# A change to a kernel

A Trainium2 kernel in raw Bass. Each change is traced through the code before it is run; then its result is given, and at the end why.

## The inputs

From the reference program:

~~~python
D_MODEL = 1024
BATCH = 1
SEQ = 1024
DEPTH = 1
N_HEADS = 8
N_KV_HEADS = 2
HEAD_DIM = 64
ATTN_WIDTH = N_HEADS * HEAD_DIM
CONV_CH = D_MODEL - ATTN_WIDTH
N_IDX_HEADS = 8
IDX_DIM = 64
TOPK_MAX = 256
CONV_K = 31
D_FF = 4 * D_MODEL
ROPE_THETA = 500000.0
Q_BLOCK = 128
EPS = 1e-6
SPLITS = (ATTN_WIDTH, N_KV_HEADS * HEAD_DIM, N_KV_HEADS * HEAD_DIM,
          N_IDX_HEADS * IDX_DIM, IDX_DIM, N_IDX_HEADS, 2 * CONV_CH)
D_IN = ATTN_WIDTH + 4 * N_KV_HEADS * HEAD_DIM // 2 + N_IDX_HEADS * IDX_DIM + IDX_DIM + N_IDX_HEADS + 2 * CONV_CH
CHUNK = 64
MIX_WIDTH = D_MODEL
POOL_WIDTH = D_MODEL // 2
POOL_GROUPS = 4
POOL_GROUP_DIM = POOL_WIDTH // POOL_GROUPS
POOL_WINDOWS = (2, 4, 8, 16)
GDN_WIDTH = MIX_WIDTH - POOL_WIDTH
GDN_HEADS = 4
GDN_HEAD_DIM = GDN_WIDTH // GDN_HEADS
CONV_WIDTH = 4
D_FF_2 = 4 * D_MODEL
IN_WIDTH = POOL_WIDTH + 4 * GDN_WIDTH + 2 * GDN_HEADS
_drawn_inputs = setup_inputs
def setup_inputs(seed=0):
    out = dict(first_inputs(seed))
    for name, value in second_inputs(seed + 1).items():
        if name != "x":
            out[name + "_2"] = value
    return out
def setup_inputs(seed=0):
    import zlib
    import numpy as np
    out = dict(_drawn_inputs(seed))
    spreads = {}
    factors = {'b_ada': 3.071,
     'g_mix': 8.0,
     'conv_b': 30.944,
     'conv_norm_g': 23.09,
     'conv_norm_b': 43.07,
     'g_mlp': 5.419,
     'norm_mix_2': 3.5,
     'gdn_norm_2': 22.654,
     'norm_mlp_2': 11.621,
     'norm_final_2': 7.854,
     'pool_scale_2': 3.428}
    for name, (base, spread) in spreads.items():
        noise = np.random.default_rng([zlib.crc32(name.encode()), seed]).standard_normal(out[name].shape)
        drawn = base * np.exp(spread * noise) if base else spread * noise
        out[name] = __import__('jax').numpy.asarray(drawn.astype(out[name].dtype))
    for name, factor in factors.items():
        out[name] = (out[name] * factor).astype(out[name].dtype)
    return out
~~~

## The kernel

This version passes the check below. Parts that the changes do not touch are left out, as marked.

~~~python
from contextlib import ExitStack
import numpy as np
import concourse.bass as bass
from concourse import mybir
ALU = mybir.AluOpType
ACT = mybir.ActivationFunctionType
AX = mybir.AxisListType
F32 = mybir.dt.float32
F32R = mybir.dt.float32r
I32 = mybir.dt.int32
P = 128
S = 1024
D = 1024
NT = S // P
NK = D // P
HALF = 512
DFF = 4 * D
EPS = 1e-6
NH, NKV, HD = 8, 2, 64
# ... lines 20 to 22 left out
ROT = HD // 4
HROT = ROT // 2
# ... lines 25 to 39 left out
IDX_TILES = [t for t in range(NT) if (t + 1) * P > TOPK]
# ... lines 41 to 45 left out
VEC = {}
# ... lines 47 to 50 left out
    VEC[_name] = (_n, _n + _rows)
    _n += _rows
NVEC = _n
def build(nc, a, out):
    with ExitStack() as ctx:
        sems = {}
        def sem(name):
            if name not in sems:
                sems[name] = ctx.enter_context(nc.semaphore(name))
            return sems[name]
        BASE = 16512
        AX_, ARAW, AWHI, AWLO, AH, AU, AC = (BASE + 1024 * n for n in (0, 32, 48, 64, 80, 144, 176))
        def at(name, shape, dt, offset):
            return nc.alloc_sbuf_tensor_at(name, shape, dt, offset=offset).ap()
        K1 = 1024
        x = at("x", [P, NT, D], F32, AX_)
        raw = at("raw", [P, 4, 1024], F32, ARAW)
        w_hi = at("w_hi", [P, 4, 1024], F32R, AWHI)
        w_lo = at("w_lo", [P, 4, 1024], F32R, AWLO)
        h_hi = at("h_hi", [P, NK, S], F32R, AH)
        h_lo = at("h_lo", [P, NK, S], F32R, AH + 32 * K1)
        xn = at("xn", [P, NT, D], F32, AU)
        h_f = at("h_f", [P, NK, S], F32, AH + 32 * K1)
# ... lines 74 to 107 left out
        ident = small("ident", [P, P])
        ones = small("ones", [P, P])
        vec = small("vec", [P, P])
        cw = small("cw", [P, P])
        cw2 = small("cw2", [P, TAPS * 12])
        mod = small("mod", [P, 6 * NK])
        csil = small("csil", [P, NK])
        eps = small("eps", [P, 1])
        zero = small("zero", [P, 1])
        scl = small("scl", [P, 2, NK])
# ... lines 118 to 120 left out
        cosv = small("cosv", [P, NT, HROT])
# ... lines 122 to 144 left out
        AD = off[0]
        tmp2 = at("tmp2", [P, 2, HALF], F32, AD)
# ... lines 147 to 159 left out
        junk = at("junk", [P, 2, D], F32, AD + 4 * K1)
# ... lines 161 to 171 stand in the diff
        zc = at("zc", [P, GH, S], F32, AU + 16 * K1)
# ... lines 173 to 183 left out
        for i, base in enumerate((AH, AH + 32 * K1, AWHI)):
# ... lines 185 to 187 left out
        ps = nc.alloc_psum_tensor("ps", [P, 8, HALF], F32).ap()
        def v3(ap, n):
            return ap.rearrange("p (n m) -> p n m", n=n)
        def vcol(name, i=0):
            return vec[:, VEC[name][0] + i:VEC[name][0] + i + 1]
        def vcols(name):
            return vec[:, VEC[name][0]:VEC[name][1]]
        def kp(name):
# ... lines 196 to 203 stand in the diff
            if kind == "tm":
# ... lines 205 to 209 left out
            else:
                c0 = COL_CU + (j % 2) * CONV_CH + (j // 2) * P
                cu_slot[j] = len(used)
# ... lines 213 to 234 stand in the diff
        assert len(used) == W_FIRST
        raw_in = [sem(f"raw_in{r}") for r in range(4)]
# ... lines 237 to 255 left out
        PAIRED = [("x", 0), ("x", 1), ("z", 0), ("x", 2), ("z", 1), ("x", 3), ("z", 2), ("z", 3)]
# ... lines 257 to 263 stand in the diff
            ch_read.append({"pool": ("pool_u", c + 1), "qkv": ("taps", 3 * (c + 1)), "z": ("z_silu", c + 1)}[kind])
            ch_free.append({"pool": ("pm_out", c + 1), "qkv": ("l2_done", c + 1) if c < 2 * GH else ("conv_silu", c + 1),
# ... lines 266 to 268 left out
        SETS = 3
# ... lines 270 to 309 left out
        PER_CU = len(INDEX) // len(INDEX_CU)
# ... lines 311 to 321 left out
        LN_BANK = (1, 7)
# ... lines 323 to 331 stand in the diff
                n = NH * t + i
                MICRO.append(("scores", t, i))
                if 1 <= t < NT - 1 and i == 4:
                    MICRO.append(("split_q", t + 1, 0))
# ... lines 336 to 343 stand in the diff
                    MICRO.append(("wsplit", WSPLIT_SLOTS[n], 0))
                MICRO.append(("exp", t, i))
                MICRO += [(kind, half, 0) for kind, half in LN_SLOTS.get(n, [])]
                if n:
                    MICRO.append(("values",) + last)
                for ti, at_slots in TOPK_SLOTS.items():
# ... lines 350 to 357 stand in the diff
                if t and i == 1:
                    MICRO.append(("out", t - 1, 0))
# ... lines 360 to 368 left out
        for kind, t, i in MICRO:
            if kind == "scores":
                unit_of[kind, t, i] = len(units)
                units.append(("masked", NH * t + i + 1))
# ... lines 373 to 379 stand in the diff
                    tp_of[t, i, g] = len(tp_free)
                    n_out += 1
# ... lines 382 to 386 left out
            if kind == "out":
# ... lines 388 to 390 left out
                tp_count.append(n_full)
            if kind == "gate":
# ... lines 393 to 402 stand in the diff
        block = ctx.enter_context(nc.Block())
        @block.sync
        def _(sp):
            n = 0
# ... lines 407 to 413 stand in the diff
                with sp.Fori(0, GROUPS) as g:
                    for s in range(8):
                        sp.wait_ge(sem("split_done"), g * 8 + (freed0 + s - 3))
                        if s < 4:
                            dst = v3(raw[:, s, :], NK)
                            src = up[:, :, bass.ds(g * 512 + s * P, P)]
                        else:
                            j, kk = (s - 4) // 2, s % 2
                            dst = v3(raw[:, s - 4, :], 2)
                            src = down[:, :, bass.ds(g * 4 + 2 * kk, 2), j * HALF:(j + 1) * HALF].rearrange("l p k n -> (l p) k n")
                        sp.dma_start(dst, src).then_inc(raw_in[s % 4], 16)
# ... lines 425 to 439 left out
        def _(pool):
# ... lines 441 to 476 left out
            for n, (kind, _, (n1, n2)) in enumerate(slots):
# ... lines 478 to 496 left out
                if m == M_OUT:
# ... lines 498 to 501 left out
                                    ALU.subtract).then_inc(sem("pool_step"), 1)
# ... lines 503 to 510 stand in the diff
                                pool.wait_ge(sem("score_full"), unit_of["scores", t - 2, NH - 1] + 1)
                            g.tensor_tensor(q_hi[:, t % 2], qT[:, :, tok], zero.unsqueeze(2).to_broadcast([P, 4, P]),
                                            ALU.add).then_inc(sem("q_hi"), 1)
# ... lines 514 to 516 left out
                        if kind == "conv":
                            for d, (unit, tap, taps) in enumerate(DIAGS):
                                if t <= CONV_K * unit + tap < i:
# ... lines 520 to 524 left out
                                    for dst, col in zip((diag_hi, diag_lo), cols):
                                        g.tensor_tensor(dst[:, d % 2, 0:taps, :],
# ... lines 527 to 532 stand in the diff
                    split(m, n, n1 * n2)
                m += 1
            def mlp(k, n0, m0, before):
                def slot(g, s):
                    r = s % 4
                    pool.wait_ge(raw_in[r], g * 32 + (16 * (n0 // 4) + 16 * (s // 4 + 1)))
                    g_.tensor_tensor(w_hi[:, r, :], raw[:, r, :], zero.to_broadcast([P, 1024]),
                                     ALU.add).then_inc(sem("w_hi_done"), 1)
                    pool.wait_ge(sem("w_hi_done"), g * 8 + (m0 + s + 1))
# ... lines 542 to 640 left out
                        pool.wait_ge(prep_sem("mm", t), prep_count("mm", t, "turn"))
                        pool.wait_ge(prep_sem("pool", t), prep_count("pool", t, "t0"))
                    else:
                        pool.wait_ge(prep_sem("mm", t), prep_count("mm", t, f"z{l - 1}"))
# ... lines 645 to 651 left out
        def _(act):
# ... lines 653 to 668 left out
            s.activation(sinv, angt[:, 0], ACT.Sin).then_inc(sem("sines"), 1)
            s.activation(angt[:, 1], angt[:, 0], ACT.Sin, scale=0.5).then_inc(sem("sines"), 1)
# ... lines 671 to 683 left out
            def paired_stats(half, i, src_wait):
# ... lines 685 to 692 left out
                if PAIRED[i] == ("z", 3):
# ... lines 694 to 707 stand in the diff
                act.wait_ge(sem("norm_turned"), 2 * NK * k + u + 1)
# ... lines 709 to 717 stand in the diff
                s.activation(pr_qi[:, t, 0:IDX_N], ps[:, t, 0:IDX_N], ACT.Copy).then_inc(sem("tm_out0"), 1)
            for t in range(NT):
                act.wait_ge(sem("tm_full"), NT + t + 1)
                s.activation(pr_qi[:, t, IDX_N:NH * HD], ps[:, t, 0:KI_AT], ACT.Copy).then_inc(sem("tm_out1"), 1)
# ... lines 722 to 728 left out
            def turn(n0, hi, whole):
                for n in range(n0, n0 + 10):
                    act.wait_ge(sem("pr_tp"), n + 1)
                    s.activation(turned(n), ps[:, 4 + n % 4, :], ACT.Copy).then_inc(sem("pr_turned"), 1)
# ... lines 733 to 735 left out
            def relu_step(n):
# ... lines 737 to 741 left out
                s.activation(relu[:, n % 2, 0:w], ps[:, 4 + 2 * (n % 2):6 + 2 * (n % 2), :]
                             .rearrange("p a b -> p (a b)")[:, 0:w], ACT.Relu,
                             scale=HD ** -0.5).then_inc(sem("relu_done"), 1)
# ... lines 745 to 757 left out
            for t in range(NT):
# ... lines 759 to 761 left out
                s.activation(pr_q[:, t, :].rearrange("p (j h d) -> p h j d", h=2, d=HD),
                             ps[:, t, :].rearrange("p (h j d) -> p h j d", h=2, d=HD),
                             ACT.Copy).then_inc(sem("tm_outq"), 1)
            for t in range(NT):
                act.wait_ge(sem("tm_full"), 3 * NT + t + 1)
                s.activation(pr_k[:, t, :], ps[:, t, 0:P], ACT.Copy).then_inc(sem("tm_outk"), 1)
# ... lines 768 to 773 stand in the diff
                s.activation(glu_hi[:, NCC - 1 - c, :], glu[:, NCC - 1 - c, :], ACT.Copy).then_inc(sem("rounded"), 1)
            for kind, t, i in MICRO:
                w = (t + 1) * P
                cols = slice(t * HALF, (t + 1) * HALF)
                if kind == "turn":
                    n = NH * t + i
                    for g in range(t // 4 + 1):
# ... lines 781 to 785 left out
                        s.activation(probT[:, n % 2, 4 * g:4 * g + nb, :], ps[:, 4 + u % 2, 0:nb * P]
                                     .rearrange("p (b q) -> p b q", q=P), ACT.Copy).then_inc(sem("tp_out"), 1)
                if kind == "exp":
# ... lines 789 to 791 left out
                    if i == 0 and t >= 2:
# ... lines 793 to 798 stand in the diff
                    s.activation(h_hi[:, 0:4, t * P:(t + 1) * P], ps[:, 4 + u % 2, :].rearrange("p (c q) -> p c q", q=P),
                                 ACT.Copy).then_inc(sem("attn_hi"), 1)
                if kind == "conv":
                    for unit in range(2 * NCC):
                        if t < CONV_K * (unit + 1) <= i:
                            act.wait_ge(sem("tap_used"), CONV_K * (unit + 1))
                            c, half = unit % NCC, unit // NCC
                            s.activation(conv[:, c, half * HALF:(half + 1) * HALF], ps[:, 7, :], ACT.Identity,
                                         bias=vcol("conv_b", c)).then_inc(sem("conv_out"), 1)
# ... lines 808 to 813 left out
                if kind == "ln_scale":
# ... lines 815 to 817 left out
                    s.activation(tmp2[:, 1, :], ps[:, LN_BANK[t], :], ACT.Sqrt, scale=1.0 / CONV_CH,
                                 bias=eps).then_inc(sem("ln_sd"), 1)
# ... lines 820 to 829 left out
                    act.wait_ge(sem("gate_mm"), 2 * t + i + 1)
# ... lines 831 to 896 left out
            def aux_out(i):
# ... lines 898 to 903 left out
                if kind == "qkv" and c < 2 * GH:
                    act.wait_ge(sem("l2_mm"), c + 1)
                    s.activation(y, both, ACT.Sqrt, scale=float(GD) if c < GH else 1.0,
                                 bias=eps2 if c < GH else eps).then_inc(sem("l2_sd"), 1)
            for i in range(len(CH2) + 1):
                if i < len(CH2):
# ... lines 910 to 918 left out
                    if kind == "qkv":
                        s.activation(y, pair(i), ACT.Copy,
                                     scale=cw2[:, 3 * 12 + c:3 * 12 + c + 1]).then_inc(sem("tap0"), 1)
# ... lines 922 to 956 left out
                    act.wait_ge(prep_sem("mm", t), prep_count("mm", t, f"z{l}"))
# ... lines 958 to 961 left out
                    act.wait_ge(prep_sem("mm", t), prep_count("mm", t, "val"))
                    s.activation(b["val"], x1, ACT.Copy).then_inc(prep_sem("act", t), 1)
                    act.wait_ge(prep_sem("mm", t), prep_count("mm", t, "kct"))
# ... lines 965 to 993 left out
        def _(dve):
            v = nc.vector
            chain = [0]
            def link(ins):
                chain[0] += 1
                ins.then_inc(sem("dve_step"), 1)
                dve.wait_ge(sem("dve_step"), chain[0])
# ... lines 1001 to 1010 left out
            dve.wait_ge(sem("rows_in"), 16 * (len(VEC) + 3))
# ... lines 1012 to 1014 left out
            dve.wait_ge(sem("pool_mem"), 3 + HROT)
# ... lines 1016 to 1023 left out
            c3 = 2 * np.pi - c1 - c2
            for cc in (c1, c2, c3):
# ... lines 1026 to 1044 stand in the diff
                link(v.reciprocal(rs[:, ts], sd[:, ts]))
                link(v.tensor_scalar(ss[:, ts], ss[:, ts], EPS, D * EPS * EPS, ALU.mult, ALU.add))
                dve.wait_ge(sem("norm_ss"), paired_ss("z", 4 * half + 3))
                v.tensor_tensor(ss2[:, ts], ss2[:, ts], ss[:, ts], ALU.add).then_inc(sem("norm_v"), 1)
# ... lines 1049 to 1052 left out
            def norm_rest(k, u):
                c, half = u % NK, u // NK
                cols = slice(half * HALF, (half + 1) * HALF)
                dve.wait_ge(sem("norm_f"), 2 * NK * k + u + 1)
# ... lines 1057 to 1072 stand in the diff
                    v.tensor_copy(pr_ki[:, t, r * HD:(r + 1) * HD], ps[:, t, KI_AT:KI_AT + HD]).then_inc(sem("tm_out2"), 1)
                v.tensor_scalar(wi[:, t, :], ps[:, t, WI_AT:WI_AT + NH], NH ** -0.5, None,
# ... lines 1075 to 1150 left out
            rest(1, k_lo, kT, k_hi)
# ... lines 1152 to 1158 stand in the diff
                if kind == "scores":
                    bias = cmask[:, 2 * P - w:2 * P] if t < IDX_TILES[0] else score[t]
# ... lines 1161 to 1166 left out
                    v.tensor_tensor_reduce(prob[:, n % 2, 0:w],
                                           ps[:, 2 * (u % 2):2 * (u % 2) + 2, :]
                                           .rearrange("p a b -> p (a b)")[:, 0:w], bias, 1.0, -3.4e38,
                                           ALU.add, ALU.max, smax[:, h:h + 1]).then_inc(sem("masked"), 1)
# ... lines 1171 to 1185 left out
                if kind == "out":
                    u = tp_of[t, "o"]
                    dve.wait_ge(sem("attn_hi"), t + 1)
# ... lines 1189 to 1206 stand in the diff
                        v.scalar_tensor_tensor(conv[:, c, cols], ps[:, LN_BANK[t], :], -1.0 / CONV_CH, conv[:, c, cols],
                                               ALU.mult, ALU.add).then_inc(sem("ln_cent"), 1)
                if kind == "ln_scale":
# ... lines 1210 to 1214 left out
                    for c in range(NCC):
                        dve.wait_ge(sem("ln_scaled"), NCC * t + c + 1)
                        v.tensor_scalar(conv[:, c, cols], conv[:, c, cols], vcol("conv_norm_g", c),
                                        vcol("conv_norm_b", c), ALU.mult, ALU.add).then_inc(sem("ln_aff"), 1)
                if kind == "ln_silu":
                    for c in range(NCC):
# ... lines 1221 to 1233 stand in the diff
                        v.tensor_tensor(h_lo[:, 4 + c, cols], conv[:, c, cols], h_hi[:, 4 + c, cols].bitcast(F32),
                                        ALU.subtract).then_inc(sem("conv_lo"), 1)
            def mixed1(n):
# ... lines 1237 to 1245 left out
                v.tensor_tensor(tmp2[:, n % 2, :], ps[:, n % 8, :], gate1[:, cols], ALU.mult).then_inc(sem("gated"), 1)
                dve.wait_ge(sem("gated"), n + 1)
                v.tensor_tensor(x[:, t, cols], x[:, t, cols], tmp2[:, n % 2, :], ALU.add).then_inc(sem("x_mixed"), 1)
# ... lines 1249 to 1396 left out
                        dve.wait_ge(prep_sem("mm", t - SETS), prep_count("mm", t - SETS, "kct"))
                    v.tensor_tensor(b["z"], hb(tri), tb(gs["g"][:, t, :]), ALU.mult).then_inc(prep_sem("dve", t), 1)
                if kind == "head_a":
                    dve.wait_ge(prep_sem("mm", t), prep_count("mm", t, "gb"))
# ... lines 1401 to 1405 left out
                    dve.wait_ge(prep_sem("mm", t), prep_count("mm", t, "gram"))
# ... lines 1407 to 1411 left out
                    dve.wait_ge(prep_sem("mm", t), prep_count("mm", t, "kq"))
# ... lines 1413 to 1416 left out
                    dve.wait_ge(prep_sem("mm", t), prep_count("mm", t, "turn"))
                    v.tensor_tensor(b["u"], hb(ident), x1, ALU.subtract).then_inc(prep_sem("dve", t), 1)
                if kind == "level_tu":
                    dve.wait_ge(prep_sem("mm", t), prep_count("mm", t, f"u{l}"))
# ... lines 1421 to 1426 left out
                    dve.wait_ge(prep_sem("mm", t), prep_count("mm", t, "ktp"))
# ... lines 1428 to 1431 left out
                    dve.wait_ge(prep_sem("mm", t), prep_count("mm", t, "vtp"))
# ... lines 1433 to 1488 left out
        def _(pe):
            mm = nc.tensor.matmul
            pe.wait_ge(sem("ident_ready"), 2)
            pe.wait_ge(sem("rows_in"), 16 * (len(VEC) + 3))
            nc.tensor.transpose(ps[:, 0, 0:NVEC], rowsv[0:NVEC, 0, :], ident[0:NVEC, 0:NVEC])
            n = CONV_K * NCC
            nc.tensor.transpose(ps[:, 1, 0:n], rowsv[0:n, 1, :], ident[0:n, 0:n])
            n = TAPS * 12
# ... lines 1497 to 1511 stand in the diff
                    pe.wait_ge(sem("norm_xn"), NT * k + 4 * half + 4)
# ... lines 1513 to 1515 left out
                last.then_inc(sem("norm_turned"), 1)
            def turn_again(k, u0):
                for u in range(u0, u0 + 4):
                    pe.wait_ge(sem("norm_hi"), 2 * NK * k + u - 4 + 1)
                    norm_turn(k, u)
            def cm(m, half, bank, after, full, norm_k=None):
                r = m % 4
                cols = slice(half * HALF, (half + 1) * HALF)
                for k in range(NK):
                    if norm_k is not None:
                        pe.wait_ge(sem("norm_lo"), 2 * NK * norm_k + NK * half + k + 1)
# ... lines 1527 to 1534 left out
            def tm(m, t, k0, width, hi, lo, start, stop, bank=None):
# ... lines 1536 to 1538 left out
                for k in range(2):
                    wh, wl = (w[:, r, 0:2 * width].rearrange("p (k n) -> p k n", k=2)[:, k, :] for w in (w_hi, w_lo))
                    mm(o, hi[:, k0 + k, tok], wh, start=(start and k == 0), stop=False)
                    mm(o, hi[:, k0 + k, tok], wl, start=False, stop=False)
# ... lines 1543 to 1561 stand in the diff
                            pe.wait_ge(sem("glu_ready"), 6)
                        if kk == 0 and j == 2 and t == NT // 2:
# ... lines 1564 to 1571 left out
            def cu(i, after=None):
                c, part = i // 2, i % 2
# ... lines 1574 to 1612 left out
            def index_in(i):
                n0 = PER_CU * (i - 2)
# ... lines 1615 to 1642 left out
            for kind, t, i in MICRO:
# ... lines 1644 to 1683 left out
                if kind == "conv":
                    for k in range(t, i):
# ... lines 1686 to 1697 left out
                        src = slice(PAD + half * HALF + lo - tap, PAD + (half + 1) * HALF - tap)
                        mm(o, diag_hi[:, n % 2, d, :], glu_hi[:, gc, src], start=(tap == 0), stop=False)
# ... lines 1700 to 1711 stand in the diff
                        last = mm(ps[:, LN_BANK[t], :], ones, conv[:, c, t * HALF:(t + 1) * HALF], start=(c == 0),
                                  stop=(c == NCC - 1))
                    last.then_inc(sem("ln_mean"), 1)
                if kind == "ln_sum":
                    pe.wait_ge(sem("ln_cent"), NCC * (t + 1))
                    for c in range(NCC):
                        pe.wait_ge(sem("ln_sq"), NCC * t + c + 1)
                        mm(ps[:, LN_BANK[t], :], ones, squares[:, c, :], start=(c == 0),
                           stop=(c == NCC - 1)).then_inc(sem("ln_summed"), 1)
# ... lines 1721 to 1729 stand in the diff
                    last = tm(M_OUT + t, i, 2 * t, HALF, h_hi, h_lo, t == 0, False)
# ... lines 1731 to 1762 left out
            def mlp(k, m0, evicted, evicted_all, after_last):
# ... lines 1764 to 1783 left out
                base = 2 * NK * nk
                pe.wait_ge(sem("norm_hi"), base + NK)
# ... lines 1786 to 1794 left out
                    pe.wait_ge(sem("norm_hi"), base + NK + 4 + s + 1)
# ... lines 1796 to 1829 left out
                    pe.wait_ge(sem("norm_hi"), 4 * NK + 4 + 2 * i + 1)
# ... lines 1831 to 1833 left out
            pe.wait_ge(sem("norm_hi"), 5 * NK)
# ... lines 1835 to 1839 left out
            pe.wait_ge(sem("norm_hi"), 6 * NK)
            for i in range(len(CH2) + 1):            pe.wait_ge(sem("norm_lo"), 6 * NK)
# ... lines 1842 to 1886 left out
                    last.then_inc(prep_sem("mm", t), 1)
# ... lines 1888 to 1896 left out
                       stop=True).then_inc(prep_sem("mm", t), 1)
# ... lines 1898 to 1914 left out
                    turns(x0, kc[:, :, tok]).then_inc(prep_sem("mm", t), 1)
                    pe.wait_ge(prep_sem("dve", t), prep_count("dve", t, "u5"))
                    turns(x1, vc[:, :, tok]).then_inc(prep_sem("mm", t), 1)
# ... lines 1918 to 1971 left out
~~~

## The check

Each version is built for the chip and then run in the instruction-level simulator with its race detector on. The run must end, and the outputs must be finite and agree with the reference within bounds. A version can fail by a data race, a semaphore race, a deadlock, NaN or inf, wrong values, a read of memory that it has not written, or a refusal by the build. The simulator fills memory that was never written with NaN and refuses most reads of bytes that still belong to an earlier tile. The race detector takes semaphore waits and drains, with what follows from them, as order. Queue order serves between TensorE's matmuls and transposes, except in the row-tile case below; on another engine it does not order a compute instruction's write after an earlier compute instruction's read, whatever the distance. It also counts as data races, when nothing orders them, two engines on one PSUM bank and 32-partition quadrant, reads included; two matmuls from different row tiles of one tiling mode into one bank and quadrant; and two Pool instructions in which different Q7 cores both read or both write the same 16 partitions, the cores being counted from each operand's start partition. A wait on an engine's compute instruction covers its earlier compute instructions. Most reads of SBUF or PSUM bytes last written under another tensor's name are refused, padding included.

## Change 1, to the kernel above

~~~diff
--- before.py
+++ after.py
@@ -161,11 +161,13 @@
         rowsv = at("rowsv", [P, 3, P], F32, AD)
         rowsi = at("rowsi", [NT, P], I32, AD + 2 * K1)
         rowsp = at("rowsp", [NT, P], F32, AD + 3 * K1)
-        angt = at("angt", [P, 4, NT, HROT], F32, AD + 4 * K1)
+        angt = at("angt", [P, 4, NT, HROT], F32, AD + 20 * K1)
         gate2 = at("gate2", [P, D], F32, AD + 12 * K1)
         gate1 = at("gate1", [P, D], F32, AD + 16 * K1)
         frow = at("frow", [P, D], F32, AD + 20 * K1)
-        gdiag = at("gdiag", [P, NK, P], F32, AX_ + 28 * K1)
+        mod_sum = at("mod_sum", [P, 2, D], F32, AD + 12 * K1)
+        gate_sum = [at("gate_sum1", [P, D], F32, AWHI), at("gate_sum2", [P, D], F32, AWLO)]
+        mlp_sum = [at("shift_sum", [P, D], F32, AWHI + 4 * K1), at("scale_sum", [P, D], F32, AWLO + 4 * K1)]
         qc = at("qc", [P, GH, S], F32, AX_)
         kc = at("kc", [P, GH, S], F32, AX_ + 16 * K1)
         vc = at("vc", [P, GH, S], F32, AU)
@@ -196,8 +198,9 @@
             return a[name].rearrange("l (k p) n -> (l p) k n", p=P) if len(a[name].shape) == 3 else a[name]
         w_ada, w_in, w_out = kp("w_ada"), kp("w_in"), kp("w_out")
         slots = []
-        for j in range(2 * NK):
-            slots.append(("ada", w_ada[:, :, j * P:(j + 1) * P], (NK, P)))
+        for part in range(2):
+            for k in range(NK):
+                slots.append(("ada0", w_ada[:, k, part * D:(part + 1) * D], (1, D)))
         IN_ORDER = [("tm", 0), ("tm", 1)] + [("cu", i) for i in range(6)] + [("tm", 2), ("tm", 3), ("cu", 6), ("cu", 7)]
         tm_slot, cu_slot, used = {}, {}, []
         for kind, j in IN_ORDER:
@@ -213,22 +216,26 @@
                 slots.append(("w", w_in[:, :, c0:c0 + P], (NK, P)))
                 used.append(("cm_full", 2 * j + 2))
         M_OUT = len(used)
-        for j in range(2 * NK, 6 * NK):
-            slots.append(("ada", w_ada[:, :, j * P:(j + 1) * P], (NK, P)))
+        for part in range(2, 6):
+            for k in range(NK):
+                slots.append(("ada", w_ada[:, k, part * D:(part + 1) * D], (1, D)))
         for j in (0, 1, 0, 1):
             for kk in range(4):
                 slots.append(("w", w_out[:, 2 * kk:2 * kk + 2, j * HALF:(j + 1) * HALF], (2, HALF)))
         N_FIRST = len(slots)
         assert N_FIRST % 4 == 0
-        nw = nada = 0
+        nw = nada = nada0 = 0
         freed = []
         for kind, _, _ in slots:
             if kind == "w":
                 nw += 1
                 freed.append(("split_done", nw))
+            elif kind == "ada0":
+                nada0 += 1
+                freed.append(("ada0_sum", nada0))
             else:
                 nada += 1
-                freed.append(("ada_done", nada))
+                freed.append(("ada_sum", nada))
         W_FIRST = nw
         for n in range(4):
             used += [("wo_part", 3 * n + kk + 1) for kk in range(3)] + [("wo_full", 4 * (n + 1))]
@@ -257,7 +264,7 @@
         def paired_ss(kind, t):
             return SS_BASE[2] + NT * (t // 4) + PAIRED.index((kind, t % 4)) + 1
         TURN_BANK = {k: [(c % 4) + 4 * half for half in range(2) for c in range(NK)] for k in (1, 3)}
-        TURN_BANK[0] = [u % 8 for u in range(2 * NK)]
+        TURN_BANK[0] = [4 + u % 4 for u in range(2 * NK)]
         TURN_BANK[2] = [c % 4 for c in range(NK)] + [(7, 1, 3, 5)[c % 4] for c in range(NK)]
         ch_read, ch_free = [], []
         for kind, c in CH2:
@@ -323,9 +330,10 @@
         LN_SLOTS = {26: [("ln_mean", 0)], 27: [("ln_square", 0)], 28: [("ln_sum", 0)], 29: [("ln_scale", 0)],
                     30: [("ln_gate", 0)], 31: [("ln_silu", 0)],
                     62: [("ln_mean", 1), ("ln_square", 1)], 63: [("ln_sum", 1), ("ln_scale", 1)]}
-        GATE_SLOTS = {57: [("gdiag", 0, 0)], 58: [("gate", 0, 0), ("gate", 0, 1)],
-                      59: [("gdiag", 1, 0)], 60: [("gate", 1, 0), ("gate", 1, 1)]}
-        WSPLIT_SLOTS = {48: 0, 52: 1}
+        N_ADA = 4 * NK
+        ADA_SLOTS = {8 * i // 5: i for i in range(N_ADA)}
+        GATE_SLOTS = {43: [("modsum", 0, 0)], 57: [("gate", 0, 0), ("gate", 0, 1)], 58: [("gate", 1, 0), ("gate", 1, 1)]}
+        WSPLIT_SLOTS = {60: 0, 62: 1}
         MICRO = [("split_q", 0, 0), ("split_q", 1, 0)]
         for t in range(NT):
             for i in range(NH):
@@ -336,8 +344,6 @@
                 last = (t, i - 1) if i else (t - 1, NH - 1)
                 if n:
                     MICRO.append(("turn",) + last)
-                if n < 4 * NK:
-                    MICRO.append(("ada", n, n + 1))
                 if taps_by(n + 1) > taps_by(n):
                     MICRO.append(("conv", taps_by(n), taps_by(n + 1)))
                 if n in WSPLIT_SLOTS:
@@ -350,8 +356,8 @@
                     if n in at_slots:
                         done, of = n - at_slots[0], len(at_slots)
                         MICRO += [("topk", ti, r) for r in range(ROUNDS * done // of, ROUNDS * (done + 1) // of)]
-                if n < 4 * NK:
-                    MICRO.append(("ada_out", n, n + 1))
+                if n in ADA_SLOTS:
+                    MICRO.append(("ada", ADA_SLOTS[n], 0))
                 MICRO += GATE_SLOTS.get(n, [])
                 if n and i == 0:
                     MICRO.append(("divide", t - 1, 0))
@@ -373,7 +379,7 @@
         tp_of, tp_free = {}, []
         tp_count = []
         tp_last, tp_outs = [], []
-        n_full = n_out = n_ada = 0
+        n_full = n_out = 0
         for kind, t, i in MICRO:
             if kind == "turn":
                 for g in range(t // 4 + 1):
@@ -393,10 +399,9 @@
                 tp_of["gate", t, i] = len(tp_free)
                 tp_free.append(("gate_out", 2 * t + i + 1))
                 tp_count.append(n_full)
-            if kind == "ada":
-                tp_of["ada", t] = len(tp_free)
-                n_ada += 1
-                tp_free.append(("mod_out", n_ada))
+            if kind == "modsum":
+                tp_of["modsum"] = len(tp_free)
+                tp_free.append(("scale_ready", 2))
                 tp_count.append(n_full)
         HEADS = [j + 4 * half for j in range(4) for half in range(2)]
         x_mid = nc.dram_tensor("x_mid", [NT, P, D], F32, kind="Internal").ap()
@@ -407,7 +412,9 @@
             for kind, src, (n1, n2) in slots:
                 if n >= 4:
                     sp.wait_ge(sem(freed[n - 4][0]), freed[n - 4][1])
-                dst = raw[:, n % 4, 0:n1 * n2].rearrange("p (k n) -> p k n", k=n1)
+                dst = raw[:, n % 4, 0:n1 * n2]
+                if n1 > 1:
+                    dst = dst.rearrange("p (k n) -> p k n", k=n1)
                 sp.dma_start(dst, src).then_inc(raw_in[n % 4], 16)
                 n += 1
             def mlp(k, n0, freed0, up, down):
@@ -503,8 +510,23 @@
                     pool.wait_ge(sem("pool_step"), 19 + 2)
                     pool.wait_ge(sem("cm_full"), 4 * NCC)
                     pool.wait_ge(sem("pr_tp"), 20)
+                    for acc in gate_sum:
+                        g.memset(acc, 0.0).then_inc(sem("gate_zero"), 1)
                     for kind, t, i in MICRO:
                         tok = slice(t * P, (t + 1) * P)
+                        if kind == "ada":
+                            part, k = t // NK, t % NK
+                            acc = (gate_sum[0], mlp_sum[0], mlp_sum[1], gate_sum[1])[part]
+                            r = (2 * NK + M_OUT + t) % 4
+                            pool.wait_ge(sem("ada_prod"), t + 1)
+                            if k:
+                                pool.wait_ge(sem("ada_sum"), t)
+                            elif part in (0, 3):
+                                pool.wait_ge(sem("gate_bias"), 32)
+                            if k or part in (0, 3):
+                                g.tensor_tensor(acc, acc, raw[:, r, :], ALU.add).then_inc(sem("ada_sum"), 1)
+                            else:
+                                g.tensor_copy(acc, raw[:, r, :]).then_inc(sem("ada_sum"), 1)
                         if kind == "split_q":
                             pool.wait_ge(sem("pr_turned"), 16 if t < NT // 2 else 20)
                             if t >= 2:
@@ -527,6 +549,8 @@
                                                         ident.unsqueeze(1).to_broadcast([P, taps, P]), col,
                                                         ALU.mult).then_inc(sem("diag_ready"), 1)
                         if kind == "wsplit":
+                            pool.wait_ge(sem("gate_mm"), 4)
+                            pool.wait_ge(sem("scale_ready"), 2)
                             split(M_OUT + t, n + t, 2 * HALF)
                     pool.wait_ge(sem("pv_done"), NH * NT)
                 if m not in (M_OUT, M_OUT + 1):
@@ -694,14 +718,18 @@
                     act.wait_ge(sem("norm_v"), half + 1)
                     s.activation(sd[:, t - 3:t + 1], ss2[:, t - 3:t + 1], ACT.Sqrt, scale=1.0 / D,
                                  bias=zero).then_inc(sem("norm_sd"), 1)
+            def keep(half):
+                for u in range(NK * half, NK * (half + 1)):
+                    act.wait_ge(sem("norm_turned"), u + 1)
+                    s.activation(h_f[:, u % NK, half * HALF:(half + 1) * HALF], ps[:, TURN_BANK[0][u], :],
+                                 ACT.Copy).then_inc(sem("xn_kept"), 1)
             def norm0(scale, bias):
                 for u in range(2 * NK):
-                    c = u % NK
-                    act.wait_ge(sem("norm_turned"), u + 1)
-                    if u >= 2:
-                        act.wait_ge(sem("norm_lo"), u - 1)
-                    s.activation(tmp2[:, u % 2, :], ps[:, u % 8, :], ACT.Identity, scale=scale(c),
-                                 bias=bias(c)).then_inc(sem("norm_f"), 1)
+                    c, cols = u // 2, slice((u % 2) * HALF, (u % 2 + 1) * HALF)
+                    f = h_f[:, c, cols]
+                    s.activation(h_hi[:, c, cols], f, ACT.Identity, scale=scale(c), bias=bias(c)).then_inc(sem("norm_hi"), 1)
+                    act.wait_ge(sem("norm_hi"), u + 1)
+                    s.activation(f, f, ACT.Identity, scale=scale(c), bias=bias(c)).then_inc(sem("norm_f"), 1)
             def norm_unit(k, u, scale, bias):
                 c, half = u % NK, u // NK
                 cols = slice(half * HALF, (half + 1) * HALF)
@@ -709,9 +737,11 @@
                 src = ps[:, TURN_BANK[k][u], :]
                 s.activation(h_f[:, c, cols], src, ACT.Identity, scale=scale(c), bias=bias(c)).then_inc(sem("norm_f"), 1)
                 s.activation(h_hi[:, c, cols], src, ACT.Identity, scale=scale(c), bias=bias(c)).then_inc(sem("norm_hi"), 1)
-            act.wait_ge(sem("scale_ready"), 1)
             for half in range(2):
                 stats(0, half, lambda e, t: e.wait_ge(sem(f"x_in{t // 4}"), 64))
+                keep(half)
+            act.wait_ge(sem("xn_kept"), 2 * NK)
+            act.wait_ge(sem("scale_ready"), 1)
             norm0(lambda c: scl[:, 0, c:c + 1], lambda c: mod[:, c:c + 1])
             for t in range(NT):
                 act.wait_ge(sem("tm_full"), t + 1)
@@ -768,6 +798,9 @@
                 s.activation(vtok[:, t, :], ps[:, t, P:2 * P], ACT.Copy).then_inc(sem("tm_outk"), 1)
             sigmoids(3)
             turn(10, k_hi, kT)
+            act.wait_ge(sem("gate_zero"), 2)
+            for acc, part in zip(gate_sum, (2, 5)):
+                act.dma_start(acc[0:1, :], a["b_ada"][:, part * D:(part + 1) * D]).then_inc(sem("gate_bias"), 16)
             act.wait_ge(sem("cm_full"), 4 * NCC)
             for c in range(NCC):
                 act.wait_ge(sem("glu_ready"), 2 * NCC + 1)
@@ -793,6 +826,11 @@
                         act.wait_ge(sem("o_ready"), t - 1)
                     s.activation(prob[:, n % 2, 0:w], prob[:, n % 2, 0:w], ACT.Exp, scale=HD ** -0.5,
                                  bias=snm[:, h:h + 1], accum_out=ssum[:, t % 2, h:h + 1]).then_inc(sem("exp_done"), 1)
+                if kind == "ada":
+                    n = 2 * NK + M_OUT + t
+                    act.wait_ge(raw_in[n % 4], 16 * (n // 4 + 1))
+                    s.activation(raw[:, n % 4, :], raw[:, n % 4, :], ACT.Copy,
+                                 scale=csil[:, t % NK:t % NK + 1]).then_inc(sem("ada_prod"), 1)
                 if kind == "out":
                     u = tp_of[t, "o"]
                     act.wait_ge(sem("tp_full"), tp_count[u])
@@ -1026,19 +1064,33 @@
                 link(v.scalar_tensor_tensor(angt[:, 0], angt[:, 1], -cc, angt[:, 0], ALU.mult, ALU.add))
             v.tensor_scalar(angt[:, 0], angt[:, 0], 3.1415925, -3.1415925, ALU.min,
                             ALU.max).then_inc(sem("angle_ready"), 1)
-            dve.wait_ge(sem("sines"), 2)
-            link(v.tensor_tensor(cosv, angt[:, 1], angt[:, 1], ALU.mult))
-            link(v.tensor_scalar(cosv, cosv, -2.0, 1.0, ALU.mult, ALU.add))
-            dve.wait_ge(sem("ada_done"), 2 * NK)
-            link(v.tensor_tensor(mod[:, 0:2 * NK], ps[:, 4, 0:2 * NK], vec[:, VEC["b_ada"][0]:VEC["b_ada"][0] + 2 * NK], ALU.add))
-            v.scalar_tensor_tensor(scl[:, 0, :], mod[:, NK:2 * NK], 1.0, vcols("g_mix"), ALU.add,
-                                   ALU.mult).then_inc(sem("scale_ready"), 1)
             def inverse(q, half):
                 ts = slice(4 * half, 4 * half + 4)
                 dve.wait_ge(sem("norm_sd"), SD_BASE[q] + half + 1)
                 link(v.reciprocal(rs[:, ts], sd[:, ts]))
                 for t in range(4 * half, 4 * half + 4):
                     v.tensor_scalar(xn[:, t, :], x[:, t, :], rs[:, t:t + 1], None, ALU.mult).then_inc(sem("norm_xn"), 1)
+            def ada0(n0, n1):
+                for n in range(n0, n1):
+                    part, k = n // NK, n % NK
+                    dve.wait_ge(raw_in[n % 4], 16 * (n // 4 + 1))
+                    if k:
+                        dve.wait_ge(sem("ada0_sum"), n)
+                        v.scalar_tensor_tensor(mod_sum[:, part, :], raw[:, n % 4, :], csil[:, k:k + 1], mod_sum[:, part, :],
+                                               ALU.mult, ALU.add).then_inc(sem("ada0_sum"), 1)
+                    else:
+                        v.tensor_scalar(mod_sum[:, part, :], raw[:, n % 4, :], csil[:, k:k + 1], None,
+                                        ALU.mult).then_inc(sem("ada0_sum"), 1)
+            dve.wait_ge(sem("csil_ready"), 1)
+            ada0(0, 4)
+            inverse(0, 0)
+            ada0(4, 10)
+            inverse(0, 1)
+            ada0(10, 16)
+            dve.wait_ge(sem("mod_mm"), 1)
+            link(v.tensor_tensor(mod[:, 0:2 * NK], ps[:, 3, 0:2 * NK], vec[:, VEC["b_ada"][0]:VEC["b_ada"][0] + 2 * NK], ALU.add))
+            v.scalar_tensor_tensor(scl[:, 0, :], mod[:, NK:2 * NK], 1.0, vcols("g_mix"), ALU.add,
+                                   ALU.mult).then_inc(sem("scale_ready"), 1)
             def paired_inverse(half):
                 ts = slice(4 * half, 4 * half + 4)
                 dve.wait_ge(sem("norm_sd"), SD_BASE[2] + 2 * half + 1)
@@ -1057,16 +1109,14 @@
                 dve.wait_ge(sem("norm_hi"), 2 * NK * k + u + 1)
                 v.tensor_tensor(h_lo[:, c, cols], h_f[:, c, cols], h_hi[:, c, cols].bitcast(F32),
                                 ALU.subtract).then_inc(sem("norm_lo"), 1)
-            for half in range(2):
-                inverse(0, half)
             for u in range(2 * NK):
-                c, half = u % NK, u // NK
-                cols = slice(half * HALF, (half + 1) * HALF)
+                c, cols = u // 2, slice((u % 2) * HALF, (u % 2 + 1) * HALF)
                 dve.wait_ge(sem("norm_f"), u + 1)
-                v.tensor_copy(h_hi[:, c, cols], tmp2[:, u % 2, :]).then_inc(sem("norm_hi"), 1)
-                dve.wait_ge(sem("norm_hi"), u + 1)
-                v.tensor_tensor(h_lo[:, c, cols], tmp2[:, u % 2, :], h_hi[:, c, cols].bitcast(F32),
+                v.tensor_tensor(h_lo[:, c, cols], h_f[:, c, cols], h_hi[:, c, cols].bitcast(F32),
                                 ALU.subtract).then_inc(sem("norm_lo"), 1)
+            dve.wait_ge(sem("sines"), 2)
+            link(v.tensor_tensor(cosv, angt[:, 1], angt[:, 1], ALU.mult))
+            link(v.tensor_scalar(cosv, cosv, -2.0, 1.0, ALU.mult, ALU.add))
             for t in range(NT):
                 dve.wait_ge(sem("tm_out1"), t + 1)
                 for r in range(2):
@@ -1152,7 +1202,6 @@
             for c in range(NCC):
                 gc = NCC - 1 - c
                 rest(2 + c, glu_lo[:, gc, :], glu[:, gc, :], glu_hi[:, gc, :])
-            nmod = 0
             for kind, t, i in MICRO:
                 w = (t + 1) * P
                 cols = slice(t * HALF, (t + 1) * HALF)
@@ -1189,18 +1238,13 @@
                     v.tensor_tensor(h_lo[:, 0:4, t * P:(t + 1) * P], v3(ps[:, 4 + u % 2, :], 4),
                                     h_hi[:, 0:4, t * P:(t + 1) * P].bitcast(F32),
                                     ALU.subtract).then_inc(sem("attn_lo"), 1)
-                if kind == "ada_out":
-                    u = tp_of["ada", t]
-                    m0 = 2 * NK + t
-                    dve.wait_ge(sem("ada_done"), 2 * NK + i)
-                    v.tensor_tensor(mod[:, m0:2 * NK + i], ps[:, 4 + u % 2, 0:i - t],
-                                    vec[:, VEC["b_ada"][0] + m0:VEC["b_ada"][0] + 2 * NK + i],
-                                    ALU.add).then_inc(sem("mod_out"), 1)
-                    nmod += 1
-                    if i == 4 * NK:
-                        dve.wait_ge(sem("mod_out"), nmod)
-                        v.scalar_tensor_tensor(scl[:, 1, :], mod[:, 4 * NK:5 * NK], 1.0, vcols("g_mlp"), ALU.add,
-                                               ALU.mult).then_inc(sem("scale_ready"), 1)
+                if kind == "modsum":
+                    dve.wait_ge(sem("mod_mm"), 2)
+                    m0 = VEC["b_ada"][0]
+                    link(v.tensor_tensor(mod[:, 3 * NK:5 * NK], ps[:, 4 + tp_of["modsum"] % 2, 0:2 * NK],
+                                         vec[:, m0 + 3 * NK:m0 + 5 * NK], ALU.add))
+                    v.scalar_tensor_tensor(scl[:, 1, :], mod[:, 4 * NK:5 * NK], 1.0, vcols("g_mlp"), ALU.add,
+                                           ALU.mult).then_inc(sem("scale_ready"), 1)
                 if kind == "ln_mean":
                     dve.wait_ge(sem("ln_mean"), t + 1)
                     for c in range(NCC):
@@ -1221,13 +1265,6 @@
                         dve.wait_ge(sem("ln_sig"), NCC * t + c + 1)
                         v.tensor_tensor(conv[:, c, cols], conv[:, c, cols], squares[:, c, :],
                                         ALU.mult).then_inc(sem("ln_silu"), 1)
-                if kind == "gdiag":
-                    base = (2 * NK, 5 * NK)[t]
-                    for c in range(NK):
-                        if t:
-                            dve.wait_ge(sem("gate_mm"), 1 + c // 4)
-                        v.tensor_scalar(gdiag[:, c, :], ident, mod[:, base + c:base + c + 1], None,
-                                        ALU.mult).then_inc(sem("gdiag_ready"), 1)
                 if kind == "ln_lo":
                     for c in range(NCC):
                         dve.wait_ge(sem("conv_hi"), NCC * t + c + 1)
@@ -1497,15 +1534,12 @@
             nc.tensor.transpose(ps[:, 2, 0:n], rowsv[0:n, 2, :], ident[0:n, 0:n]).then_inc(sem("rows_tp"), 1)
             pe.wait_ge(sem("rowsp_ready"), 1)
             nc.tensor.transpose(ps[:, 3, 0:NT], rowsp, ident[0:NT, 0:NT]).then_inc(sem("rows_tp"), 1)
-            def ada(n, j, out_col):
-                pe.wait_ge(raw_in[n % 4], 16 * (n // 4 + 1))
-                wt = v3(raw[:, n % 4, :], NK)
-                for k in range(NK):
-                    last = mm(out_col, wt[:, k, :], csil[:, k:k + 1], start=(k == 0), stop=(k == NK - 1))
-                last.then_inc(sem("ada_done"), 1)
-            pe.wait_ge(sem("csil_ready"), 1)
-            for j in range(2 * NK):
-                ada(j, j, ps[:, 4, j:j + 1])
+            def mod_cols(o, sums):
+                for part in range(2):
+                    for c in range(NK):
+                        last = mm(o[:, NK * part + c:NK * part + c + 1], sums[part][:, c * P:(c + 1) * P], ones[:, 0:1],
+                                  start=True, stop=True)
+                last.then_inc(sem("mod_mm"), 1)
             def norm_turn(k, u):
                 c, half = u % NK, u // NK
                 if c == 0:
@@ -1543,19 +1577,19 @@
                     last = mm(o, lo[:, k0 + k, tok], wh, start=False, stop=(stop and k == 1))
                 return last
             for u in range(2 * NK):
-                if u >= 8:
-                    pe.wait_ge(sem("norm_f"), u - 7)
+                if u >= 4:
+                    pe.wait_ge(sem("xn_kept"), u - 3)
                 norm_turn(0, u)
+            pe.wait_ge(sem("ada0_sum"), 2 * NK)
+            mod_cols(ps[:, 3, :], [mod_sum[:, part, :] for part in range(2)])
             def tm_in(j):
                 width = TM_COLS[j][1]
                 for kk in range(4):
                     m = tm_slot[j] + kk
                     pe.wait_ge(sem("split_done"), m + 1)
                     for t in range(NT):
-                        if j == 0 and t % 4 == 0:
-                            pe.wait_ge(sem("norm_lo"), NK * (t // 4) + 2 * kk + 2)
-                            if kk == 0:
-                                pe.wait_ge(sem("norm_f"), 2 * NK)
+                        if j == 0 and t == 0:
+                            pe.wait_ge(sem("norm_lo"), 4 * kk + 4)
                         if kk == 0 and j == 1:
                             pe.wait_ge(sem("tm_out0"), t + 1)
                         if kk == 0 and j == 2 and t == 0:
@@ -1700,12 +1734,11 @@
                         mm(o, diag_hi[:, n % 2, d, :], glu_lo[:, gc, src], start=False, stop=False)
                         mm(o, diag_lo[:, n % 2, d, :], glu_hi[:, gc, src], start=False,
                            stop=(tap == CONV_K - 1)).then_inc(sem("tap_used"), 1)
-                if kind == "ada":
-                    u = tp_of["ada", t]
-                    if u >= 2:
-                        pe.wait_ge(sem(tp_free[u - 2][0]), tp_free[u - 2][1])
-                    for j in range(t, i):
-                        ada(2 * NK + M_OUT + j, j, ps[:, 4 + u % 2, j - t:j - t + 1])
+                if kind == "modsum":
+                    u = tp_of["modsum"]
+                    pe.wait_ge(sem(tp_free[u - 2][0]), tp_free[u - 2][1])
+                    pe.wait_ge(sem("ada_sum"), 3 * NK)
+                    mod_cols(ps[:, 4 + u % 2, :], mlp_sum)
                 if kind == "ln_mean":
                     pe.wait_ge(sem("conv_out"), NCC * (t + 1))
                     for c in range(NCC):
@@ -1721,9 +1754,8 @@
                 if kind == "gate":
                     u = tp_of["gate", t, i]
                     pe.wait_ge(sem(tp_free[u - 2][0]), tp_free[u - 2][1])
-                    pe.wait_ge(sem("gdiag_ready"), NK * (t + 1))
-                    mm(ps[:, 4 + u % 2, :], ones, gdiag[:, 4 * i:4 * i + 4, :].rearrange("p a b -> p (a b)"),
-                       start=True, stop=True).then_inc(sem("gate_mm"), 1)
+                    pe.wait_ge(sem("ada_sum"), N_ADA if t else NK)
+                    mm(ps[:, 4 + u % 2, :], ones, gate_sum[t][:, i * HALF:(i + 1) * HALF], start=True, stop=True).then_inc(sem("gate_mm"), 1)
                 if kind == "mixed":
                     pe.wait_ge(sem("split_done"), M_OUT + t + 1)
                     pe.wait_ge(sem("attn_lo"), i + 1)
~~~

### Trace

1. Hunks in order.
 - angt moves to AD+20K (1 KiB). mod_sum is new at AD+12K..20K. gate_sum and mlp_sum are laid over w_hi/w_lo slots 0 and 1. gdiag is dropped.
 - The ada slots become sixteen `ada0` and 32 `ada` loads of [P, 1024], freed by `ada0_sum` and `ada_sum`.
 - TURN_BANK[0] becomes banks 4 to 7.
 - ADA_SLOTS, GATE_SLOTS and WSPLIT_SLOTS move, and `modsum` replaces `ada_out` in the tp rotation.
 - The sync DMA gets a 2-D dst.
 - Pool adds the memsets, the `ada` sums and two wsplit waits.
 - ACT adds `keep`, a new norm0, the bias DMAs and the `ada` product.
 - DVE adds ada0 and modsum, and moves cosv.
 - PE adds mod_cols, and its waits in turn, tm_in and gate change.

2. Does the new arithmetic give the same modulation? `w_ada[:, k, part*D:(part+1)*D]` holds row k*128+p on partition p, and csil[:, k] is its scalar. mod_sum[p, n] is the sum over k. `mm(o[:, col], sums[:, c*P:(c+1)*P], ones[:, 0:1])` sums over partitions and gives 128 outputs in one column. That is the projection. The Trainium skill's PSUM page says that a first matmul clears bits and not data, so sixteen single-column starts in one bank leave earlier columns whole. This closes.

3. Startup slots. Slot n is loaded after freed[n-4]: slot 4 waits `ada0_sum` 1, slot 10 waits 7, slot 15 waits 12, and slot 16, the first w slot, waits 13. DVE for n=0 waits raw_in[0] 16 and writes part 0. n=1 waits `ada0_sum` 1 before reading it. n=8 begins part 1. n=9 waits 9. n=15 waits raw_in[3] 64 and ends at count 16. Each raw slot has one DMA in flight, so its count has one meaning.

4. Can the mixed order of stats, turns and ada0 hang? ACT stats half 0 gives norm_sd. DVE, after ada0(0,4), gives norm_xn 4. PE turns u=0..3 into banks 4..7, and u=4 waits xn_kept 1 for bank 4. keep(0) drains eight units. ACT then does stats half 1, DVE inverse(0,1), and PE u=8..15, where u=15 waits xn_kept 12 for unit 11 in bank 7. ada0(10,16) needs only SP. PE then waits `ada0_sum` 16. No cycle appears.

5. Bank 3 held the rowsp transpose. Its visible neighbours are the DVE angle steps, which come before ada0; an ACT reader would come before xn_kept 12. mod_cols follows both waits. DVE reads bank 3 after `mod_mm` 1. The first tm_in write to banks 0..7 waits norm_lo 4, issued by DVE after that read and after ACT's norm_f, itself after all keeps. The removed norm_f wait is thereby covered.

6. Norm0 in place. keep writes h_f, and ACT waits xn_kept 16. For u=0, h_hi is produced, norm_hi 1 is waited for, and f is rewritten. DVE waits norm_f 1, which covers the h_hi write before it, and writes h_lo over the same bytes. PE reads them as h_lo. Units now run c=u//2; tm_in kk=0 needs chunks 0 and 1, units 0..3, count 4; kk=3 needs 16. Totals stay 16 for norm_hi, norm_f and norm_lo, so later bases hold.

7. Does angt collide? junk covers AD+4K..12K, and stats now run while cosv is still to come, which the move avoids. mod_sum ends at AD+20K and frow shares angt's start. DVE now reads angt after the last norm_lo, while ACT could already be copying pr_qi. The base of pr_qi is left out, so an overlap cannot be asserted. cosv precedes tm_out2 on DVE.

8. Gate accumulators. Pool waits cm_full 16 and pr_tp 20 before the memsets, so PE is done with w_hi and w_lo. ACT waits gate_zero 2 before its DMAs into row 0. Pool waits gate_bias 32, the full total of both DMAs, before the first add at t=0 and at t=24. The bias lands on one partition, so the ones matmul adds it once. Does ACT's wait block Pool's waits? ACT has already finished turn(10), hence pr_tp 20, and it waited on cm_full 16 next anyway. No new dependency on a later ACT step shows in the printed lines.

9. The `ada` steps. Slot 40+t, with M_OUT=24: t=0 waits raw_in[0] 16*11. ACT scales in place, `ada_prod` t+1 releases Pool, and Pool's `ada_sum` t+1 frees the slot. For t=1 Pool waits `ada_sum` 1 before rereading acc. For t=8 and t=16 tensor_copy initialises shift and scale. t=31 falls at n=49. The w_out slot 72 waits freed[68], `ada_sum` 29. Pool operands are SBUF only, all starting at partition 0.

10. modsum at n=43 needs `ada_sum` 24, whose step i=23 falls at n=36. Shift and scale fill mod[:, 24:40] and the matching bias columns. Its PSUM bank is released by scale_ready 2, issued after the linked PSUM read. Gate 0 needs 8 sums, gate 1 needs 32, and both are earlier in MICRO. The gate slots use the same tp_free chain.

11. wsplit at n=60 and 62 overwrites slots 0 and 1. gate_mm 4 covers both gate_sum reads, and scale_ready 2 covers mlp_sum's through mod_mm. The gates stand at 57 and 58, earlier in MICRO. The positions of `mixed` are left out; its printed wait on split_done would hang if it stood before those gates, which nothing shows. The other users of AWHI, AWLO and AD+12K during attention are also left out. Earlier, slots 0 and 1 had to be free only from n=48, and gate1 from n=58.

12. Weighing. No fault follows from the printed lines. The riskiest new access is Pool's reuse of w_hi/w_lo slots 0 and 1 as accumulators; it is closed before by `cm_full` 4*NCC and after by `gate_mm` 4 with `scale_ready` 2. The remaining doubt is a race with an unprinted overlay. The forecast is a pass.

Verdict before the run: it passes the check (chance of passing: 77 in 100).

### Result

The version passed the check. It also gave the right result on a Trainium2 chip.

## Why change 1 passed

A near version deadlocked:

~~~text
DeadlockException: Deadlock detected!
simulate(): machine quiescent with 54 timeline(s) still parked — deadlock:
  core 0 I-10508: parked on SemWait { wait: SyncWait { sync_type: semaphore, id: 106, ant_name: Some("ada_sum"), wait_mode: sem_ge_imm, wait_value: Some(24), wait_reg: None }, receive_overhead_ns: 29 }
  core 0 I-1084: parked on SemWait { wait: SyncWait { sync_type: semaphore, id: 129, ant_name: Some("tap_used"), wait_mode: sem_ge_imm, wait_value: Some(189), wait_reg: None }, receive_overhead_ns: 35 }
[cut]
~~~

From that version to this one:

~~~diff
--- before.py
+++ after.py
@@ -357,4 +357,6 @@
                         done, of = n - at_slots[0], len(at_slots)
                         MICRO += [("topk", ti, r) for r in range(ROUNDS * done // of, ROUNDS * (done + 1) // of)]
+                if n in ADA_SLOTS:
+                    MICRO.append(("ada", ADA_SLOTS[n], 0))
                 MICRO += GATE_SLOTS.get(n, [])
                 if n and i == 0:
~~~

The most fragile chain is the one that frees PE at `modsum`. PE executes `pe.wait_ge(sem("ada_sum"), 3 * NK)`, value 24, and everything behind it on PE stands still until it is met. Only Pool's `ada` branch increments `ada_sum`, and that branch runs only for entries placed in MICRO.

This version appends `("ada", ADA_SLOTS[n], 0)` when `n in ADA_SLOTS`. Index i falls at 8*i//5: entry 23 at n=36, and `modsum` at n=43. ACT scales the raw slot, Pool adds it, and the count reaches 24 in time. Index 31 falls at n=49, before gate 1 at n=58 waits for 32.

The near version lacked only those two lines. ADA_SLOTS was filled but nothing read it, so neither ACT's product nor Pool's sum was issued. The message shows a wait for `ada_sum` 24 parked. Only PE's `modsum` can be that waiter: without `ada` entries Pool issues no such wait, SP would stop earlier, at `ada_sum` 1 for slot 44, and the gates wait for 8 and 32. The parked `tap_used` 189 is likely a consequence, since PE produces the taps; its waiter is not printed. The rule is from the code: a wait needs increments that are actually issued.

The trace in hindsight. The forecast was right. Steps 9 and 10 decided it: they placed i=23 at n=36 and i=31 at n=49, ahead of `modsum` at 43 and gate 1 at 58; the near run confirms that those entries are needed.

False: step 1, "`modsum` replaces `ada_out` in the tp rotation". The removed rotation entries were `tp_of["ada", t]`, under `if kind == "ada"`; `ada_out` was the DVE reader. Step 1 also lists ADA_SLOTS among the tables that move: the diff creates it, and before it the `ada` entries were appended for every `n < 4 * NK`.

Steps 5, 7 and 11 leaned on left-out lines: the earlier bank 3 reader, the base of `pr_qi`, the position of `mixed` and other users of the overlaid bytes. The checker's pass settles those doubts for the simulator, and the correct chip result is a separate run.

To carry over. When work driven by a schedule list moves to a new slot table, check that the loop really appends its entries, and that enough of them precede each wait on their semaphore.
